# A change to a kernel

A Trainium2 kernel in raw Bass. Each change is traced through the code before it is run; then its result is given, and at the end why.

## The inputs

From the reference program:

~~~python
D_MODEL = 2048
BATCH = 1
SEQ = 256
DEPTH = 1
CHUNK = 64
SB_HEADS = 8
SB_HEAD_DIM = 128
SB_WIDTH = SB_HEADS * SB_HEAD_DIM
SB_QBLOCK = 128
HG_HEADS = 8
HG_KEY_DIM = 128
HG_VAL_DIM = 128
HG_WIDTH = HG_HEADS * HG_KEY_DIM
HG_VWIDTH = HG_HEADS * HG_VAL_DIM
RMS_EPS = 1e-6
PEER_HEADS = 8
PEER_HALF = 128
PEER_QDIM = 2 * PEER_HALF
N_KEYS = 128
N_EXPERTS = N_KEYS * N_KEYS
PEER_TOPK = 16
PEER_TOKBLOCK = 128
DEEPNORM_ALPHA = (2.0 * DEPTH) ** 0.25
DEEPNORM_BETA = (8.0 * DEPTH) ** -0.25
LN_EPS = 1e-5
IN_SIZES = (SB_WIDTH, SB_WIDTH, SB_WIDTH,
            HG_WIDTH, HG_WIDTH, HG_VWIDTH, HG_VWIDTH,
            D_MODEL, D_MODEL)
IN_OFFSETS = tuple(int(v) for v in np.cumsum(IN_SIZES)[:-1])
D_IN = int(sum(IN_SIZES))
kernel_name = "hybrid_sb_hgrn2_peer_deepnorm_block"
_drawn_inputs = setup_inputs
def setup_inputs(seed: int = 0) -> dict:
    key = jax.random.key(seed)
    ks = jax.random.split(key, 20)
    def nrm(k, shape, scale):
        return jax.random.normal(k, shape, jnp.float32) * scale
    L = DEPTH
    return {
        "x": nrm(ks[0], (BATCH, SEQ, D_MODEL), 1.0),
        "c": nrm(ks[1], (BATCH, D_MODEL), 1.0),
        "w_ada": nrm(ks[2], (L, D_MODEL, 6 * D_MODEL), 0.5 * D_MODEL ** -0.5),
        "b_ada": nrm(ks[3], (L, 6 * D_MODEL), 0.01),
        "w_in": nrm(ks[4], (L, D_MODEL, D_IN), D_MODEL ** -0.5),
        "hg_lb_logits": nrm(ks[5], (DEPTH + 1, HG_WIDTH), 0.1),
        "hg_norm_g": 1.0 + nrm(ks[6], (L, HG_VWIDTH), 0.02),
        "w_branch_a": nrm(ks[7], (L, SB_WIDTH, D_MODEL), SB_WIDTH ** -0.5),
        "w_branch_b": nrm(ks[8], (L, HG_VWIDTH, D_MODEL), HG_VWIDTH ** -0.5),
        "w_out": nrm(ks[9], (L, D_MODEL, D_MODEL), DEEPNORM_BETA * D_MODEL ** -0.5),
        "ln1_g": 1.0 + nrm(ks[10], (L, D_MODEL), 0.02),
        "ln1_b": nrm(ks[11], (L, D_MODEL), 0.02),
        "peer_wq": nrm(ks[12], (L, D_MODEL, PEER_HEADS * PEER_QDIM), D_MODEL ** -0.5),
        "peer_subkeys": nrm(ks[13], (L, PEER_HEADS, 2, N_KEYS, PEER_HALF), PEER_HALF ** -0.5),
        "peer_u": nrm(ks[14], (L, N_EXPERTS, D_MODEL), D_MODEL ** -0.5),
        "peer_v": nrm(ks[15], (L, N_EXPERTS, D_MODEL), DEEPNORM_BETA),
        "ln2_g": 1.0 + nrm(ks[16], (L, D_MODEL), 0.02),
        "ln2_b": nrm(ks[17], (L, D_MODEL), 0.02),
    }
def setup_inputs(seed=0):
    import zlib
    import numpy as np
    out = dict(_drawn_inputs(seed))
    spreads = {}
    factors = {'hg_norm_g': 3.181, 'ln2_g': 2.899, 'ln2_b': 2.826}
    for name, (base, spread) in spreads.items():
        noise = np.random.default_rng([zlib.crc32(name.encode()), seed]).standard_normal(out[name].shape)
        drawn = base * np.exp(spread * noise) if base else spread * noise
        out[name] = __import__('jax').numpy.asarray(drawn.astype(out[name].dtype))
    for name, factor in factors.items():
        out[name] = (out[name] * factor).astype(out[name].dtype)
    return out
~~~

## The kernel

This version passes the check below. Parts that the changes do not touch are left out, as marked.

~~~python
import math
from contextlib import ExitStack, contextmanager
import numpy as np
import concourse.bass as bass
from concourse import mybir
F32 = mybir.dt.float32
U32 = mybir.dt.uint32
ALU = mybir.AluOpType
ACT = mybir.ActivationFunctionType
AX_X = mybir.AxisListType.X
ds = bass.ds
P = 128
TOKENS = 256
BLOCKS = TOKENS // P
D_MODEL = 2048
KT = D_MODEL // P
HEADS = 8
HEAD_DIM = 128
COLS = 256
PAIRS = HEADS * HEAD_DIM // COLS
CHUNK = KT * COLS
BRANCH_KT = HEADS * HEAD_DIM // P
LEVELS = 7
ADA_COLS = 4096
# ... lines 25 to 31 stand in the diff
ALPHA = 2.0 ** 0.25
LN_EPS = 1e-5
RMS_EPS = 1e-6
# ... lines 35 to 38 left out
EARLY_STEPS = KT // 2
# ... lines 40 to 48 left out
C_IDENT = 0
C_ONES = C_IDENT + P
C_LATER = C_ONES + P
# ... lines 52 to 58 stand in the diff
    c = np.zeros((P, C_END), np.float32)
    s, t = np.arange(P)[:, None], np.arange(P)[None, :]
    c[:, C_IDENT:C_ONES] = s == t
    c[:, C_ONES:C_LATER] = 1.0
    c[:, C_LATER:C_BEFORE] = s > t
    before = c[:, C_BEFORE:C_LEVELS].reshape(P, 3, P)
    before[:, 0] = s < t
    before[:, 1] = 1.0
    before[:, 2] = s < t
    levels = c[:, C_LEVELS:C_IOTA].reshape(P, 8, P)
    levels[:, 0] = s == t
# ... lines 70 to 76 stand in the diff
class Steps:
    def __init__(self, engine, sem):
        self.engine, self.sem, self.base, self.n = engine, sem, 0, 0
    def step(self, instruction):
        instruction.then_inc(self.sem, 1)
        self.n += 1
    def settle(self):
        self.engine.wait_ge(*self.reached())
    def reached(self):
        return self.sem, self.base + self.n
    def link(self, instruction):
        self.step(instruction)
        self.settle()
    @contextmanager
    def loop(self, count, steps):
        before = self.base + self.n
        with self.engine.Fori(0, count) as i:
            self.base, self.n = i * steps + before, 0
            yield i
# ... lines 96 to 102 stand in the diff
        def sem(name):
            return ctx.enter_context(nc.semaphore(name))
        from_one = []
        def sem1(name):
            from_one.append(sem(name))
            return from_one[-1]
        arena = sb("arena", [P, 7 * CHUNK])
        ring = [arena[:, s * CHUNK:(s + 1) * CHUNK].rearrange("p (k n) -> p k n", k=KT) for s in range(4)]
        ada_slot = [arena[:, (4 + s) * CHUNK:(5 + s) * CHUNK] for s in range(2)]
        early_slot = [arena[:, (4 + s) * CHUNK:(4 + s) * CHUNK + 2 * EARLY_TILES * P].rearrange("p (k n) -> p k n", k=2) for s in range(2)]
        branch_in = arena[:, 6 * CHUNK:7 * CHUNK].rearrange("p (a k t) -> p a k t", a=2, k=BRANCH_KT)
# ... lines 114 to 120 stand in the diff
        buf_b = sb("buf_b", [P, CHUNK])
        merged_t = buf_b[:].rearrange("p (k t) -> p k t", k=KT)
# ... lines 123 to 144 stand in the diff
        lb, lb_rest, norm_col = cols[:, 80:88], cols[:, 88:96], cols[:, 96:104]
        rms_eps = cols[:, 120:121]
        shift1_bias, scale1_bias, one_col = cols[:, 128:144], cols[:, 144:160], cols[:, 160:161]
# ... lines 148 to 159 left out
        spare += 2 * TOPK * GROUP
        gates = mod_rows[:, spare:spare + BLOCKS * SLOTS].rearrange("p (b s) -> p b s", b=BLOCKS)
        spare += BLOCKS * SLOTS
# ... lines 163 to 169 stand in the diff
            at[0] += n
            assert at[0] <= WORK, at[0]
            return work[:, at[0] - n:at[0]]
# ... lines 173 to 188 left out
        sk = part(2048).rearrange("p (c n) -> p c n", c=2 * HEADS)
        pq_t = [part(512) for _ in range(2)]
# ... lines 191 to 193 left out
        onehot = part(512)
# ... lines 195 to 197 left out
        hilo_f, expert_f = part(32), part(32)
        soft_sum = part(1)
        top_i = sb("top_i", [P, 2, TOPK], U32)
        pos = sb("pos", [P, TOPK], U32)
        hilo = sb("hilo", [P, 2, TOPK], U32)
        expert = sb("expert", [P, BLOCKS, SLOTS], U32)
# ... lines 204 to 209 stand in the diff
        s_bias = sem("late_bias_loaded")
        loaded = [sem(f"slot{s}_loaded") for s in range(4)]
        used = [sem1(f"slot{s}_used") for s in range(4)]
        ada_loaded = [sem(f"ada{s}_loaded") for s in range(2)]
        ada_used = [sem1(f"ada{s}_used") for s in range(2)]
        dve_step, act_step = sem("vector_steps"), sem("scalar_steps")
        early_loaded = [sem(f"early{s}_loaded") for s in range(2)]
        early_used = [sem1(f"early{s}_used") for s in range(2)]
        s_ones, s_first_mod = sem("ones_ready"), sem("first_products_summed")
        s_cleared, s_zero, s_sig, s_cond = sem("sums_cleared"), sem("mod_rows_cleared"), sem("cond_exp"), sem("cond_ready")
        s_mod, s_modc, s_h = sem("mod_products"), sem("mod_cols_ready"), sem("h_ready")
# ... lines 221 to 226 left out
        s_cr, s_crr, s_o, s_rs = sem("cross_products"), sem("cross_ready"), sem("o_products"), sem("rstd_ready")
        s_on, s_tr, s_bt = sem("o_normed"), sem("o_transposed"), sem1("hgrn_ready")
        s_ea, s_eb, s_a, s_am, s_bm = sem1("ga_exp"), sem1("gb_exp"), sem("branch_a"), sem1("a_merged"), sem1("b_merged")
        s_mm, s_row, s_mg = sem("mod_row_products"), sem1("mod_rows_ready"), sem1("merged_ready")
        s_xr, s_ln, s_sk = sem("x_rows_loaded"), [sem("ln1_loaded"), sem("ln2_loaded")], sem("subkeys_loaded")
        s_cen = sem("rows_read")
        s_x1, s_mid, s_xq = sem("x_mid_ready"), sem("x_mid_stored"), sem("x_quads_loaded")
        s_mean, s_avg, s_dev, s_spread = sem("quad_means"), sem("row_means"), sem("quad_variances"), sem("row_variances")
        s_y, s_var, s_std, s_xn, s_fin = sem1("out_added"), sem("ln_var"), sem("ln_rstd"), sem("x_normed"), sem("rows_final")
        s_h2, s_h2p, s_h2t = sem("h2_ready"), sem("h2_transposed"), sem("h2t_ready")
# ... lines 237 to 242 stand in the diff
        v_used = [sem1(f"v{s}_used") for s in range(V_RING)]
        s_gel, s_wgt, s_out = sem("gelu_ready"), sem("spread_weights_ready"), sem("out_stored")
        block = ctx.enter_context(nc.Block())
        halves = [slice(0, D_MODEL // 2), slice(D_MODEL // 2, D_MODEL)]
        def wait_alone(engine, sem, value):
            engine.wait_ge(sem, value)
            engine.nop(nofuse=True)
        F_ATTN = (4, 4, 4, 4)
        F_HGRN = tuple(n + m * 2 for n, m in zip(F_ATTN, (1, 1, 1, 0)))
        F_GATE = tuple(n + PAIRS for n in F_HGRN)
# ... lines 253 to 258 stand in the diff
            sp.dma_start(cols[:, 128:160], bias_cols).then_inc(s_cols, 16)
            sp.dma_start(logits, lb_logits).then_inc(s_cols, 16)
            sp.dma_start(norm_col, norm_gain).then_inc(s_cols, 16)
            for g in range(EARLY_STEPS):
                for a in range(2):
                    n = 2 * g + a
                    s = n % 4
                    sp.wait_ge(used[s], 1 + n // 4)
                    sp.dma_start(arena[:, s * CHUNK:(s + 1) * CHUNK], ada_early[n * P:(n + 1) * P, :]).then_inc(loaded[s], 16)
                sp.wait_ge(early_used[g % 2], 1 + g // 2)
# ... lines 269 to 273 left out
            def stream(turns, first, slots, filled):
                with sp.Fori(0, turns) as i:
                    for s in slots:
                        sp.wait_ge(used[s], i + (1 + filled[s]))
                        sp.dma_start(arena[:, s * CHUNK:(s + 1) * CHUNK],
                                     weights[ds((i * len(slots) + first + s) * P, P), :]).then_inc(loaded[s], 16)
# ... lines 280 to 282 left out
            sp.wait_ge(used[1], 1 + F_OUT[1])
            sp.dma_start(xr, x_rows).then_inc(s_xr, 16)
            stream(2, OUT0, range(4), F_OUT)
            sp.wait_ge(s_mg, 1 + GATES)
            sp.dma_start(sk, subkeys_t).then_inc(s_sk, 16)
# ... lines 288 to 303 stand in the diff
                    sp.dma_start(out[a * GROUP:(a + 1) * GROUP, j * QCOLS:(j + 1) * QCOLS],
                                 xo[j * GROUP:(j + 1) * GROUP, a // QUADS, a % QUADS]).then_inc(s_out, 16)
            sp.wait_ge(s_out, 16 * BLOCKS * QUADS * QUADS)
        @block.gpsimd
        def _(pool):
# ... lines 309 to 316 left out
            for g in range(2):
                with pool.Fori(0, KT // 2) as i:
                    for s in range(2):
                        pool.wait_ge(ada_used[s], i + (1 + g * KT // 2))
                        pool.dma_start(ada_slot[s], ada_late[ds((i * 2 + s) * P, P), g * ADA_COLS:(g + 1) * ADA_COLS])\
                            .then_inc(ada_loaded[s], 16)
            for s in range(2):
                pool.wait_ge(ada_used[s], 1 + KT)
            pool.dma_start(ln1, ln_rows[0:2, :].partition_broadcast(P)).then_inc(s_ln[0], 16)
            def gather_row(table, indices, n, e, slots, row_used, row_loaded):
                row = n * TOPK + e
                ring = len(slots)
# ... lines 329 to 340 stand in the diff
                if e == U_RING:
# ... lines 342 to 357 stand in the diff
        @block.scalar
        def _(act_e):
            me = Steps(act_e, act_step)
            run = nc.scalar.activation
            act_e.wait_ge(s_cols, 64)
            run(cond_sig, cond_in, ACT.Exp, scale=-1.0).then_inc(s_sig, 1)
            act_e.wait_ge(s_cond, 1)
            run(logits, logits, ACT.Exp).then_inc(s_sig, 1)
            act_e.wait_ge(s_x, 16)
            act_e.wait_ge(s_modc, 1)
# ... lines 368 to 451 left out
            with me.loop(2, 0) as i:
                for s in range(4):
# ... lines 454 to 458 left out
                    act_e.wait_ge(s_sd, i * 4 + (s + 1))
                    run(soft, soft, ACT.Exp).then_inc(s_se, 1)
            def soft_exp(n):
                act_e.wait_ge(s_sd, n)
                run(soft, soft, ACT.Exp).then_inc(s_se, 1)
            def gelu(n):
                act_e.wait_ge(u_used[U_RING - 1], n * (TOPK // U_RING) + (1 + TOPK // U_RING))
                run(gel, act, ACT.Gelu).then_inc(s_gel, 1)
            def rstd_of_groups(turn, first, last):
# ... lines 468 to 484 stand in the diff
        LEVEL_BANKS = (3, 5, 0, 3)
        @block.tensor
        def _(pe):
            mm = nc.tensor.matmul
# ... lines 489 to 501 left out
            for g in range(EARLY_STEPS):
# ... lines 503 to 507 left out
                for k in range(2):
                    pe.wait_ge(s_h, 2 * g + k + 1)
                    for c in range(EARLY_TILES):
                        first, end = g == 0 and k == 0, g == EARLY_STEPS - 1 and k == 1
# ... lines 512 to 674 left out
            def weigh_row(n, e):
                row = n * TOPK + e
                g = e // QUADS
                pe.wait_ge(v_loaded[row % V_RING], 16 * (row // V_RING + 1))
                for j in range(QUADS):
                    last = mm(ps[j * GROUP:(j + 1) * GROUP, n // HEADS * QUADS + g, :], spread_w[n % 2][:, e, :],
                              v_slot[row % V_RING][:, j * QCOLS:(j + 1) * QCOLS],
                              start=n % HEADS == 0 and e % QUADS == 0, stop=False, skip_group_check=True)
                last.then_inc(v_used[row % V_RING], 1)
# ... lines 684 to 688 left out
            def means(turn, groups):
                mean_of_quads(turn, groups, 0, q_mv[:, :, 0], s_mean, s_avg)
            def variances(turn, groups):
# ... lines 692 to 708 stand in the diff
        @block.vector
        def _(dve):
            me = Steps(dve, dve_step)
# ... lines 712 to 728 left out
            for g in range(EARLY_STEPS):
# ... lines 730 to 732 left out
                for a in range(2):
# ... lines 734 to 737 left out
                    for r in range(KT // 2):
                        factor = cond[:, a * KT // 2 + r:a * KT // 2 + r + 1]
                        if a == 0 and r == 0:
                            row = v.tensor_scalar(total, tile[:, r], factor, None, ALU.mult)
                        else:
                            row = v.scalar_tensor_tensor(out=total, in0=tile[:, r], scalar=factor, in1=total, op0=ALU.mult, op1=ALU.add)
# ... lines 744 to 752 left out
            for pair in range(PAIRS):
# ... lines 754 to 756 left out
                for h in range(2):
                    last = v.scalar_tensor_tensor(out=a_pen[:, h], in0=a_exp[:, h], scalar=-1.0, in1=before, op0=ALU.mult, op1=ALU.mult)
# ... lines 759 to 763 left out
                for h in range(2):
                    last = v.tensor_tensor(a_w[:, h], a_w[:, h], before, ALU.mult)
# ... lines 766 to 776 left out
            with me.loop(PAIRS, 9) as i:
# ... lines 778 to 795 left out
                for n in range(LEVELS):
# ... lines 797 to 801 left out
                    last = v.tensor_tensor(d[:, :, 1], c[:, :, 1], end, ALU.subtract)
# ... lines 803 to 810 left out
                for n in range(LEVELS):
# ... lines 812 to 815 left out
                    last = v.tensor_tensor(d[:, :, 1], d[:, :, 1], query[:, :, 1], ALU.mult)
# ... lines 817 to 834 left out
                for h in range(2):
                    w = slice(h * 256, (h + 1) * 256)
                    last = v.scalar_tensor_tensor(out=g_t[:, w], in0=ps[:, 7, w], scalar=norm_col[:, ds(i * 2 + h, 1)],
# ... lines 838 to 875 left out
            for i in range(2):
                for s in range(4):
# ... lines 878 to 880 left out
                    for b in range(BLOCKS):
                        last = v.scalar_tensor_tensor(out=y[:, b], in0=gate1[:, c], scalar=1.0, in1=ps[:, s, b * COLS:(b + 1) * COLS],
# ... lines 883 to 940 left out
            def choice(b, h, source, scores_ready=None, scores_read=None):
                n = b * HEADS + h
                if scores_ready is not None:
                    wait_alone(dve, *scores_ready)
                values, indices = [top_v[:, c] for c in range(2)], [top_i[:, c] for c in range(2)]
                left = [rest[:, c] for c in range(2)]
                best8(values, source)
                strike(values, indices, source, left)
                next8(values, indices, left, scores_read)
                yield
                me.step(v.tensor_copy(top_if, top_i[:]))
                me.step(v.tensor_tensor(cand, spread(top_v[:, 0], TOPK), top_v[:, 1].unsqueeze(1).to_broadcast([P, TOPK, TOPK]), ALU.add))
                wait_alone(dve, *me.reached())
                pairs, pairs_left = [cand.rearrange("p a c -> p (a c)")], [onehot[:, 0:256]]
                best8([best], pairs)
                strike([best], [pos[:]], pairs, pairs_left)
                yield
                next8([best], [pos[:]], pairs_left)
                v.tensor_scalar(soft, best, best[:, 0:1], None, ALU.subtract).then_inc(s_sd, 1)
                me.step(v.tensor_scalar(hilo[:, 0], pos[:], 4, None, ALU.logical_shift_right))
                me.link(v.tensor_scalar(hilo[:, 1], pos[:], 15, None, ALU.bitwise_and))
                me.link(v.tensor_copy(hilo_f, hilo[:].rearrange("p c k -> p (c k)")))
                me.link(v.tensor_tensor(onehot.rearrange("p (k a) -> p k a", a=TOPK), spread(hilo_f, 2 * TOPK),
                                        iota.unsqueeze(1).to_broadcast([P, 2 * TOPK, TOPK]), ALU.is_equal))
                yield
                for c in range(2):
# ... lines 967 to 975 stand in the diff
                me.link(v.tensor_reduce(soft_sum, soft, AX_X, ALU.add))
# ... lines 977 to 987 stand in the diff
                    for g in range(QUADS):
                        last = v.tensor_copy(target(k, g), source(k, g))
# ... lines 990 to 992 left out
            def experts_to_quads(b, heads):
                grouped = expert_q[:, b, :].rearrange("p (h g q) -> p h g q", h=HEADS, g=QUADS)
                by_slot = expert[:, b, :].rearrange("p (h k q) -> p h k q", h=HEADS, k=QUADS)
                to_quads(lambda k, g: grouped[k * GROUP:(k + 1) * GROUP, heads, g, :],
                         lambda k, g: by_slot[g * GROUP:(g + 1) * GROUP, heads, k, :]).then_inc(s_exq, 1)
# ... lines 998 to 1013 stand in the diff
                    dve.wait_ge(v_used[row % V_RING], 2 + row // V_RING)
                    me.link(v.tensor_tensor(xo[:, b, g], ps[:, a, :], gate2q, ALU.mult))
                    me.link(v.scalar_tensor_tensor(out=xo[:, b, g], in0=xq[:, b, g], scalar=ALPHA, in1=xo[:, b, g], op0=ALU.mult, op1=ALU.add))
# ... lines 1017 to 1022 left out
            def squares_about_mean(turn, groups):
                own = slice(groups[0], groups[-1] + 1)
# ... lines 1025 to 1029 left out
                v.tensor_tensor(q_dev[:, own], q_dev[:, own], q_mv[:, own, 1], ALU.add).then_inc(s_dev, 1)
            def finish_group(turn, a):
                rows = xo[:, a // QUADS, a % QUADS]
                dve.wait_ge(s_ln[1], 16 * QUADS)
                me.link(v.scalar_tensor_tensor(out=rows, in0=rows, scalar=q_mean[:, a:a + 1], in1=ln2q[:, 0], op0=ALU.subtract, op1=ALU.mult))
                dve.wait_ge(s_std, BLOCKS + turn + 1)
                v.scalar_tensor_tensor(out=rows, in0=rows, scalar=q_rstd[:, a:a + 1], in1=ln2q[:, 1], op0=ALU.mult, op1=ALU.add)\
# ... lines 1037 to 1046 stand in the diff
                    yield
            ROWS_IN_QUERY = (0, 2, 2, 2, 2, 2, 3, 3)
            row = 0
            for h in range(HEADS):
                for _ in choice(0, h, [ps[:, 2 + h % 2, c * P:(c + 1) * P] for c in range(2)], (s_ks, h + 1), (s_top, h + 2)):
                    pass
# ... lines 1053 to 1076 stand in the diff
                for _ in add_to_rows(1 + g, [QUADS + g]):
                    pass
                squares_about_mean(1 + g, [QUADS + g])
                finish_group(1 + g, QUADS + g)
def kernel(x, c, w_ada, b_ada, w_in, hg_lb_logits, hg_norm_g, w_branch_a, w_branch_b, w_out,
# ... lines 1082 to 1084 left out
    def f32(a):
        return np.asarray(a)
# ... lines 1087 to 1098 left out
        return np.stack(roles, axis=1).reshape(-1, P, CHUNK)
# ... lines 1100 to 1102 left out
    arrays = {
# ... lines 1104 to 1113 left out
        "lb_logits": f32(hg_lb_logits).reshape(2, HEADS, HEAD_DIM).transpose(2, 0, 1),
        "norm_gain": f32(hg_norm_g)[0].reshape(HEADS, HEAD_DIM).T,
        "ln_rows": np.stack([f32(a)[0] for a in (ln1_g, ln1_b, ln2_g, ln2_b)]),
# ... lines 1117 to 1122 stand in the diff
    args = [nc.dram_tensor(n, a.shape, F32, kind="ExternalInput").ap() for n, a in arrays.items()]
    out = nc.dram_tensor("out", (TOKENS, D_MODEL), F32, kind="ExternalOutput").ap()
    x_mid = nc.dram_tensor("x_mid", (TOKENS, D_MODEL), F32, kind="Internal").ap()
# ... lines 1126 to 1128 left out
~~~

## The check

Each version is built for the chip and then run in the instruction-level simulator with its race detector on. The run must end, and the outputs must be finite and agree with the reference within bounds. A version can fail by a data race, a semaphore race, a deadlock, NaN or inf, wrong values, a read of memory that it has not written, or a refusal by the build. The simulator fills memory that was never written with NaN and refuses most reads of bytes that still belong to an earlier tile.

## Change 1, to the kernel above

~~~diff
--- before.py
+++ after.py
@@ -25,7 +25,13 @@
 TOPK = 16
 SLOTS = HEADS * TOPK
 N_KEYS = 128
-U_RING, V_RING = 4, 8
+U_RING, V_RING = 4, 6
+DENSE = 32
+FIRST_DENSE = N_KEYS - DENSE
+GATHERED = FIRST_DENSE * N_KEYS
+BATCH = 512 // DENSE
+BATCHES = TOKENS // BATCH
+MASKS = 8
 QUADS = 4
 GROUP = P // QUADS
 QCOLS = D_MODEL // QUADS
@@ -52,7 +58,7 @@
 C_BEFORE = C_LATER + P
 C_LEVELS = C_BEFORE + 3 * P
 C_IOTA = C_LEVELS + 8 * P
-C_SAME = C_IOTA + TOPK
+C_SAME = C_IOTA + N_KEYS
 C_MEAN = C_SAME + GROUP
 C_END = C_MEAN + P
 def constants():
@@ -70,7 +76,7 @@
     for n in range(LEVELS):
         half = 1 << n
         levels[:, n + 1] = (s // (2 * half) == t // (2 * half)) & (s // half % 2 == 0) & (t // half % 2 == 1)
-    c[:, C_IOTA:C_SAME] = np.arange(TOPK)
+    c[:, C_IOTA:C_SAME] = np.arange(N_KEYS)
     c[:, C_SAME:C_MEAN] = s % GROUP == t[:, :GROUP]
     c[:, C_MEAN:C_END] = (s % GROUP == t % GROUP) / QUADS
     return c
@@ -96,7 +102,7 @@
             assert self.n == steps, (self.n, steps)
         self.base, self.n = before + count * steps, 0
 def block_kernel(nc, consts, x_rows, x_t, cond_cols, ada_early, ada_late, bias_cols, bias_late, w_early, weights, lb_logits, norm_gain,
-                 ln_rows, subkeys_t, expert_u, expert_v, x_mid, out):
+                 ln_rows, subkeys_t, expert_u, expert_v, dense_u, x_mid, out):
     with ExitStack() as ctx:
         def sb(name, shape, dt=F32):
             return ctx.enter_context(nc.sbuf_tensor(name, shape, dt))
@@ -114,7 +120,6 @@
         attn_t, hgrn_t = branch_in[:, 0], branch_in[:, 1]
         h2_t = arena[:, 6 * CHUNK:7 * CHUNK].rearrange("p (k t) -> p k t", k=KT)
         ln1 = arena[:, 4 * CHUNK:5 * CHUNK].rearrange("p (a n) -> p a n", a=2)
-        ln2q = arena[:, 6 * CHUNK:6 * CHUNK + 2 * QCOLS].rearrange("p (a c) -> p a c", a=2)
         buf_a = sb("buf_a", [P, CHUNK])
         h_t = buf_a[:].rearrange("p (k t) -> p k t", k=KT)
         xr = buf_a[:].rearrange("p (b n) -> p b n", b=BLOCKS)
@@ -123,22 +128,29 @@
         qk_t = buf_b[:].rearrange("p (i c h t) -> p i c h t", i=PAIRS, c=2, h=2)
         decay = buf_b[:].rearrange("p (l m t) -> p l m t", l=8, m=4)
         h2 = buf_b[:].rearrange("p (b n) -> p b n", b=BLOCKS)
-        xq = buf_a[:].rearrange("p (b g c) -> p b g c", b=BLOCKS, g=QUADS)
+        xq = arena[:, 6 * CHUNK:7 * CHUNK].rearrange("p (b g c) -> p b g c", b=BLOCKS, g=QUADS)
         xo = buf_b[:].rearrange("p (b g c) -> p b g c", b=BLOCKS, g=QUADS)
         mod_rows = sb("mod_rows", [P, 4 * D_MODEL])
         gate1, shift2, scale2 = (mod_rows[:, n * D_MODEL:(n + 1) * D_MODEL] for n in range(3))
         gate2q = mod_rows[:, 3 * D_MODEL:3 * D_MODEL + QCOLS]
         row = D_MODEL
         u_slot = [arena[:, s * row:(s + 1) * row] for s in (4, 5, 6, 7)]
-        v_slot = [arena[:, s * row:(s + 1) * row] for s in (8, 9, 10, 11)] + [shift2, scale2]\
-            + [arena[:, s * row:(s + 1) * row] for s in (0, 1)]
+        v_slot = [arena[:, s * row:(s + 1) * row] for s in (8, 9, 10, 11)] + [shift2, scale2]
+        dense_slot = [arena[:, s * row:(s + 1) * row] for s in (2, 3)]
+        dense_act = [buf_a[:].rearrange("p (a t) -> p a t", t=TOKENS), arena[:, 0:CHUNK].rearrange("p (a t) -> p a t", t=TOKENS)]
         late_scores = gate1.rearrange("p (c n) -> p c n", c=2 * HEADS)
+        col_mask = gate1[:, 0:MASKS * N_KEYS].rearrange("p (r n) -> p r n", r=MASKS)
+        row_mask = [gate1[:, MASKS * N_KEYS + n * 512:MASKS * N_KEYS + (n + 1) * 512].rearrange("p (t a) -> p t a", t=BATCH) for n in range(2)]
+        ln2q = gate1[:, 0:2 * QCOLS].rearrange("p (a c) -> p a c", a=2)
         cst = sb("cst", [P, C_END])
         ident, ones = cst[:, C_IDENT:C_ONES], cst[:, C_ONES:C_LATER]
         later = cst[:, C_LATER:C_BEFORE]
         before = cst[:, C_BEFORE:C_LEVELS]
         level_mask = cst[:, C_LEVELS:C_IOTA]
-        iota, same_token, mean_quads = cst[:, C_IOTA:C_SAME], cst[:, C_SAME:C_MEAN], cst[:, C_MEAN:C_END]
+        keys, iota, same_token, mean_quads = cst[:, C_IOTA:C_SAME], cst[:, C_IOTA:C_IOTA + TOPK], cst[:, C_SAME:C_MEAN], cst[:, C_MEAN:C_END]
+        halves_of = cst[:, C_LATER:C_LATER + 2 * BLOCKS * SLOTS].rearrange("p (c b s) -> p c b s", c=2, b=BLOCKS)
+        by_slot = cst[:, C_LATER + 2 * BLOCKS * SLOTS:C_IOTA].rearrange("p (n t) -> p n t", n=4)
+        row_t, minus_col_t, gate_t, minus_gate_t = (by_slot[:, n] for n in range(4))
         cols = sb("cols", [P, 162])
         cond_in, cond_sig, cond = cols[:, 0:16], cols[:, 16:32], cols[:, 32:48]
         shift1, scale1 = cols[:, 48:64], cols[:, 64:80]
@@ -163,7 +175,7 @@
         quad = mod_rows[:, spare:spare + BLOCKS * QUADS * 14].rearrange("p (a n) -> p a n", a=BLOCKS * QUADS)
         q_stats, q_mv, q_mean, q_dev = quad[:, :, 0:6], quad[:, :, 6:8], quad[:, :, 8], quad[:, :, 9]
         q_rstd, q_log = quad[:, :, 10], quad[:, :, 11]
-        WORK = 5332
+        WORK = 4864
         work = sb("work", [P, WORK])
         at = [0]
         def part(n):
@@ -204,6 +216,10 @@
         late = pq_t[0][:, 0:256].rearrange("p (c n) -> p c n", c=2)
         act, gel, wgt = part(TOPK), part(TOPK), part(TOPK)
         wgt_q = part(TOPK)
+        gates_left = part(BLOCKS * SLOTS).rearrange("p (b s) -> p b s", b=BLOCKS)
+        col_t = part(TOKENS)
+        distance = [pq_t[1][:, n * N_KEYS:(n + 1) * N_KEYS] for n in range(2)]
+        products = [xr[:, 1], sk.rearrange("p c n -> p (c n)")]
         expert_q = sb("expert_q", [P, BLOCKS, SLOTS], U32)
         ps = ctx.enter_context(nc.psum_tensor("ps", [P, 8, 512], F32))
         s_const, s_x, s_cols = sem("const_loaded"), sem("x_loaded"), sem("cols_loaded")
@@ -237,6 +253,11 @@
         s_pq, s_ks, s_top, s_late = sem("pq_ready"), sem("key_scores"), sem1("scores_read"), sem1("late_scores_kept")
         s_sd, s_se, s_ex, s_gt = sem("soft_in"), sem("soft_exp"), sem("experts_ready"), sem("gates_ready")
         s_exq = sem("experts_in_quads")
+        dense_loaded = [sem(f"dense{s}_loaded") for s in range(2)]
+        dense_used = [sem1(f"dense{s}_used") for s in range(2)]
+        s_dact, s_tok, s_slot = sem("dense_act_ready"), sem("choice_transposed"), sem("choice_by_slot")
+        s_col, s_colv, s_rowm, s_gmm, s_dw = sem("col_masks_act"), sem("col_masks_dve"), sem("row_masks"), sem("gate_products"), sem("dense_weights")
+        s_dv = sem("dense_v_added")
         u_loaded = [sem(f"u{s}_loaded") for s in range(U_RING)]
         u_used = [sem1(f"u{s}_used") for s in range(U_RING)]
         v_loaded = [sem(f"v{s}_loaded") for s in range(V_RING)]
@@ -253,6 +274,21 @@
         F_OUT = tuple(n + m * GATES for n, m in zip(F_GATE, (1, 1, 1, 0)))
         F_QUERY = tuple(n + 2 for n in F_OUT)
         F_END = tuple(n + m * 4 for n, m in zip(F_QUERY, (1, 1, 0, 0)))
+        EARLY_DENSE = 4
+        FIRST_MASKS = 6
+        late_steps = [(n, e) for n in range(1, 6) for e in range(1, TOPK, 2)]
+        dense_steps = [(n, e) for n in range(1, 6) for e in range(TOPK)]
+        mask_steps = [(n, e) for n in range(FIRST_MASKS, HEADS + 1) for e in range(TOPK)]
+        v_steps = [(n, e) for n in range(HEADS + 2, 2 * HEADS - 1) for e in range(TOPK)]
+        def shares(steps, first, last):
+            count = last - first
+            return {step: range(first + i * count // len(steps), first + (i + 1) * count // len(steps)) for i, step in enumerate(steps)}
+        DENSE_U_AT = shares(dense_steps, 4 * EARLY_DENSE, 4 * DENSE)
+        DENSE_V_AT = shares(v_steps, 0, 4 * DENSE)
+        TOKENS_AT = {(FIRST_MASKS + t * 3 // BATCH // TOPK, t * 3 // BATCH % TOPK): [] for t in range(TOKENS)}
+        for t in range(TOKENS):
+            TOKENS_AT[FIRST_MASKS + t * 3 // BATCH // TOPK, t * 3 // BATCH % TOPK].append(t)
+        SOFT_AT = {late_steps[5 * h + 3]: [h] for h in range(HEADS)}
         @block.sync
         def _(sp):
             sp.dma_start(cols[:, 0:16], cond_cols).then_inc(s_cols, 16)
@@ -288,16 +324,23 @@
             stream(4, QUERY0, range(2), F_QUERY)
             for s in range(2):
                 sp.wait_ge(used[s], 1 + F_END[s])
+            for a in range(DENSE):
+                sp.wait_ge(dense_used[a % 2], 1 + a // 2)
+                sp.dma_start(dense_slot[a % 2], dense_u[a * P:(a + 1) * P, :]).then_inc(dense_loaded[a % 2], 16)
+            sp.wait_ge(s_mid, 16 * BLOCKS)
+            for s in range(2):
+                sp.wait_ge(dense_used[s], 1 + DENSE // 2)
+            for j in range(QUADS):
+                sp.dma_start(xq[j * GROUP:(j + 1) * GROUP].rearrange("t b g c -> t (b g) c"),
+                             x_mid.rearrange("(a t) (j c) -> j t a c", t=GROUP, j=QUADS)[j]).then_inc(s_xq, 16)
+            for a in range(DENSE, 2 * DENSE):
+                sp.wait_ge(dense_used[a % 2], 1 + a // 2)
+                sp.dma_start(dense_slot[a % 2], expert_v[GATHERED + (a - DENSE) * P:GATHERED + (a - DENSE + 1) * P, :])\
+                    .then_inc(dense_loaded[a % 2], 16)
+            sp.wait_ge(s_gmm, TOKENS)
             for j in range(QUADS):
                 sp.dma_start(ln2q[j * GROUP:(j + 1) * GROUP], ln_rows[2:4, j * QCOLS:(j + 1) * QCOLS].partition_broadcast(GROUP))\
                     .then_inc(s_ln[1], 16)
-            for b in range(BLOCKS):
-                sp.wait_ge(s_x1, b + 1)
-                sp.dma_start(x_mid[b * P:(b + 1) * P, :], xr[:, b]).then_inc(s_mid, 16)
-            sp.wait_ge(s_mid, 16 * BLOCKS)
-            for j in range(QUADS):
-                sp.dma_start(xq[j * GROUP:(j + 1) * GROUP].rearrange("t b g c -> t (b g) c"),
-                             x_mid.rearrange("(a t) (j c) -> j t a c", t=GROUP, j=QUADS)[j]).then_inc(s_xq, 16)
             for a in range(BLOCKS * QUADS):
                 sp.wait_ge(s_fin, a + 1)
                 for j in range(QUADS):
@@ -329,12 +372,16 @@
                 wait_alone(pool, row_used[row % ring], 1 + row // ring)
                 column = n % HEADS * TOPK + e
                 pool.indirect_dma_start(slots[row % ring], None, table,
-                                        bass.IndirectOffsetOnAxis(ap=indices[:, n // HEADS, column:column + 1], axis=0))\
+                                        bass.IndirectOffsetOnAxis(ap=indices[:, n // HEADS, column:column + 1], axis=0),
+                                        bounds_check=GATHERED - 1, oob_is_err=False)\
                     .then_inc(row_loaded[row % ring], 16)
             def gather_u(n, e):
                 gather_row(expert_u, expert, n, e, u_slot, u_used, u_loaded)
             def gather_v(n, e):
                 gather_row(expert_v, expert_q, n, e, v_slot, v_used, v_loaded)
+            for b in range(BLOCKS):
+                pool.wait_ge(s_x1, b + 1)
+                pool.dma_start(x_mid[b * P:(b + 1) * P, :], xr[:, b]).then_inc(s_mid, 16)
             wait_alone(pool, s_ex, 1)
             for e in range(TOPK):
                 gather_u(0, e)
@@ -342,16 +389,13 @@
                     wait_alone(pool, s_exq, 1)
                 if e >= U_RING and e % 2:
                     gather_v(0, (e - U_RING) // 2)
-            wait_alone(pool, used[0], 1 + F_END[0])
-            for e in range(V_RING - 2, V_RING):
-                gather_v(0, e)
             for n in range(1, BLOCKS * HEADS):
                 wait_alone(pool, s_ex, n + 1)
                 for e in range(TOPK):
                     gather_u(n, e)
                     if e == 0 and n in (2, HEADS + 1):
                         wait_alone(pool, s_exq, 2 + n // HEADS)
-                    if n > 1 or e >= V_RING:
+                    if n > 1 or e >= (TOPK - U_RING) // 2:
                         gather_v(n - 1, e)
             for e in range(TOPK):
                 gather_v(BLOCKS * HEADS - 1, e)
@@ -468,17 +512,47 @@
                 act_e.wait_ge(s_spread, turn + 1)
                 me.link(run(q_log[:, first:last], ps[:, first:last, 1], ACT.Ln, bias=ln_eps))
                 run(q_rstd[:, first:last], q_log[:, first:last], ACT.Exp, scale=-0.5).then_inc(s_std, 1)
-            with me.loop(HEADS, 0) as i:
-                gelu(i)
-                nc.scalar.preload_act_table_set("natural_log_exp_and_others")
-                soft_exp(i + (HEADS + 1))
-                nc.scalar.preload_act_table_set("gelu_and_others")
-            gelu(HEADS)
-            nc.scalar.preload_act_table_set("natural_log_exp_and_others")
-            rstd_of_groups(0, 0, QUADS)
-            nc.scalar.preload_act_table_set("gelu_and_others")
-            with me.loop(HEADS - 1, 0) as i:
-                gelu(i + (HEADS + 1))
+            def dense_gelu(a):
+                act_e.wait_ge(dense_used[a % 2], 2 + a // 2)
+                run(dense_act[a // 16][:, a % 16, :], ps[:, 4 + a % 2, 0:TOKENS], ACT.Gelu).then_inc(s_dact, 1)
+            def choice_by_slot(b):
+                t = slice(b * P, (b + 1) * P)
+                act_e.wait_ge(s_tok, b + 1)
+                run(row_t[:, t], ps[:, 6, 0:P], ACT.Copy)
+                run(col_t[:, t], ps[:, 6, P:2 * P], ACT.Copy)
+                run(minus_col_t[:, t], ps[:, 6, P:2 * P], ACT.Copy, scale=-1.0)
+                run(gate_t[:, t], ps[:, 6, 2 * P:3 * P], ACT.Copy)
+                run(minus_gate_t[:, t], ps[:, 6, 2 * P:3 * P], ACT.Copy, scale=-1.0).then_inc(s_slot, 1)
+            def mask_cols(t):
+                if t >= MASKS:
+                    act_e.wait_ge(s_gmm, t - MASKS + 1)
+                act_e.wait_ge(s_slot, t // P + 1)
+                me.link(run(distance[t // 2 % 2], keys, ACT.Abs, bias=minus_col_t[:, t:t + 1]))
+                run(col_mask[:, t % MASKS], distance[t // 2 % 2], ACT.Relu, bias=gate_t[:, t:t + 1], scale=minus_gate_t[:, t:t + 1])\
+                    .then_inc(s_col, 1)
+            for n in range(BLOCKS * HEADS):
+                for e in range(TOPK):
+                    for h in SOFT_AT.get((n, e), ()):
+                        nc.scalar.preload_act_table_set("natural_log_exp_and_others")
+                        soft_exp(HEADS + h + 1)
+                        nc.scalar.preload_act_table_set("gelu_and_others")
+                    if n == FIRST_MASKS and e == 0:
+                        for b in range(BLOCKS):
+                            choice_by_slot(b)
+                    for a in DENSE_U_AT.get((n, e), ()):
+                        if a % 4 == 3:
+                            dense_gelu(a // 4)
+                    for t in TOKENS_AT.get((n, e), ()):
+                        if t % 2 == 0:
+                            mask_cols(t)
+                    if n == BLOCKS * HEADS - 1 and e == 13:
+                        nc.scalar.preload_act_table_set("natural_log_exp_and_others")
+                        rstd_of_groups(0, 0, QUADS)
+                        nc.scalar.preload_act_table_set("gelu_and_others")
+                if n == 0:
+                    for a in range(EARLY_DENSE):
+                        dense_gelu(a)
+                gelu(n)
             nc.scalar.preload_act_table_set("natural_log_exp_and_others")
             for g in range(QUADS):
                 rstd_of_groups(1 + g, QUADS + g, QUADS + g + 1)
@@ -692,17 +766,74 @@
                 mean_of_quads(turn, groups, 1, q_dev, s_dev, s_spread)
             pe.wait_ge(s_top, 1 + HEADS)
             pe.wait_ge(s_late, 1 + HEADS)
-            for n in range(BLOCKS * HEADS):
-                pe.wait_ge(s_wgt, n + 1)
+            def dense_u_piece(i):
+                a, q = i // 4, i % 4
+                if q == 0:
+                    pe.wait_ge(dense_loaded[a % 2], 16 * (a // 2 + 1))
+                    if a > 1:
+                        pe.wait_ge(s_dact, a - 1)
+                tile = dense_slot[a % 2].rearrange("p (k j) -> p k j", k=KT)
+                for k in range(4 * q, 4 * q + 4):
+                    last = mm(ps[:, 4 + a % 2, 0:TOKENS], tile[:, k, :], h2_t[:, k, :], start=k == 0, stop=k == KT - 1)
+                if q == 3:
+                    last.then_inc(dense_used[a % 2], 1)
+            def dense_v_piece(i):
+                a, q = i // 4, i % 4
+                t = DENSE + a
+                if q == 0:
+                    pe.wait_ge(dense_loaded[t % 2], 16 * (t // 2 + 1))
+                for r in range(2 * q, 2 * q + 2):
+                    for j in range(QUADS):
+                        last = mm(ps[j * GROUP:(j + 1) * GROUP, r, :], dense_act[a // 16][:, a % 16, r * GROUP:(r + 1) * GROUP],
+                                  dense_slot[t % 2][:, j * QCOLS:(j + 1) * QCOLS], start=False, stop=False, skip_group_check=True)
+                if i == 4 * DENSE - 1:
+                    last.then_inc(s_dv, 1)
+                elif q == 3:
+                    last.then_inc(dense_used[t % 2], 1)
+            def transpose_choice(b):
+                if b:
+                    pe.wait_ge(s_slot, b)
+                for c in range(2):
+                    nc.tensor.transpose(ps[:, 6, c * P:(c + 1) * P], halves_of[:, c, b, :], ident)
+                nc.tensor.transpose(ps[:, 6, 2 * P:3 * P], gates[:, b, :], ident).then_inc(s_tok, 1)
+            def spread_gates(t):
+                i = t // BATCH
+                if t % BATCH == 0:
+                    pe.wait_ge(s_rowm, i + 1)
+                    if i > 1:
+                        pe.wait_ge(s_dw, i - 1)
+                if t % 2 == 0:
+                    pe.wait_ge(s_col, t // 2 + 1)
+                else:
+                    pe.wait_ge(s_colv, t // 2 + 1)
+                mm(ps[:, 6 + i % 2, t % BATCH * DENSE:(t % BATCH + 1) * DENSE], col_mask[:, t % MASKS], row_mask[i % 2][:, t % BATCH, :],
+                   start=True, stop=True, skip_group_check=True).then_inc(s_gmm, 1)
+            for i in range(4 * EARLY_DENSE):
+                dense_u_piece(i)
+            for n in range(1, BLOCKS * HEADS + 1):
+                pe.wait_ge(s_wgt, n)
+                if n == FIRST_MASKS:
+                    pe.wait_ge(s_gt, BLOCKS * HEADS)
+                    for b in range(BLOCKS):
+                        transpose_choice(b)
+                    pe.wait_ge(s_slot, BLOCKS)
+                if n == HEADS + 1:
+                    pe.wait_ge(s_dw, BATCHES)
                 for e in range(TOPK):
-                    weigh_row(n, e)
-                    if n == HEADS and e == 6:
+                    weigh_row(n - 1, e)
+                    for i in DENSE_U_AT.get((n, e), ()):
+                        dense_u_piece(i)
+                    for t in TOKENS_AT.get((n, e), ()):
+                        spread_gates(t)
+                    for i in DENSE_V_AT.get((n, e), ()):
+                        dense_v_piece(i)
+                    if n == BLOCKS * HEADS - 1 and e == 6:
                         means(0, range(QUADS))
-                    if n == HEADS and e == 12:
+                    if n == BLOCKS * HEADS - 1 and e == 12:
                         variances(0, range(QUADS))
-                    if n == BLOCKS * HEADS - 1 and e >= QUADS and e % QUADS == 1:
+                    if n == BLOCKS * HEADS and e >= QUADS and e % QUADS == 1:
                         means(e // QUADS, [QUADS + e // QUADS - 1])
-                    if n == BLOCKS * HEADS - 1 and e >= QUADS and e % QUADS == 3:
+                    if n == BLOCKS * HEADS and e >= QUADS and e % QUADS == 3:
                         variances(e // QUADS, [QUADS + e // QUADS - 1])
             means(QUADS, [BLOCKS * QUADS - 1])
             variances(QUADS, [BLOCKS * QUADS - 1])
@@ -967,9 +1098,10 @@
                     half = onehot[:, c * 256:(c + 1) * 256].rearrange("p (k a) -> p k a", a=TOPK)
                     me.step(v.tensor_tensor(half, half, top_if[:, c].unsqueeze(1).to_broadcast([P, TOPK, TOPK]), ALU.mult))
                 me.settle()
-                me.link(v.tensor_reduce(expert_f, onehot.rearrange("p (k a) -> p k a", a=TOPK), AX_X, ALU.add))
-                me.link(v.scalar_tensor_tensor(out=expert_f[:, 0:TOPK], in0=expert_f[:, 0:TOPK], scalar=float(N_KEYS),
-                                               in1=expert_f[:, TOPK:], op0=ALU.mult, op1=ALU.add))
+                own = slice(h * TOPK, (h + 1) * TOPK)
+                me.link(v.tensor_reduce(halves_of[:, :, b, own], onehot.rearrange("p (c k a) -> p c k a", c=2, a=TOPK), AX_X, ALU.add))
+                me.link(v.scalar_tensor_tensor(out=expert_f[:, 0:TOPK], in0=halves_of[:, 0, b, own], scalar=float(N_KEYS),
+                                               in1=halves_of[:, 1, b, own], op0=ALU.mult, op1=ALU.add))
                 v.tensor_copy(expert[:, b, h * TOPK:(h + 1) * TOPK], expert_f[:, 0:TOPK]).then_inc(s_ex, 1)
                 yield
                 dve.wait_ge(s_se, n + 1)
@@ -977,11 +1109,15 @@
                 me.link(v.reciprocal(soft_sum, soft_sum))
                 v.tensor_scalar(gates[:, b, h * TOPK:(h + 1) * TOPK], soft, soft_sum, None, ALU.mult).then_inc(s_gt, 1)
                 dve.wait_ge(s_gt, n + 1)
+                me.link(v.scalar_tensor_tensor(out=gates_left[:, b, own], in0=halves_of[:, 0, b, own], scalar=float(FIRST_DENSE),
+                                               in1=gates[:, b, own], op0=ALU.is_lt, op1=ALU.mult))
             def reduce_row(n, e):
                 row = n * TOPK + e
                 s = row % U_RING
+                if row:
+                    dve.wait_ge(u_used[(row - 1) % U_RING], 2 + (row - 1) // U_RING)
                 dve.wait_ge(u_loaded[s], 16 * (row // U_RING + 1))
-                v.tensor_tensor_reduce(out=u_slot[s], in0=u_slot[s], in1=h2[:, n // HEADS], scale=1.0, scalar=0.0,
+                v.tensor_tensor_reduce(out=products[n > 0], in0=u_slot[s], in1=h2[:, n // HEADS], scale=1.0, scalar=0.0,
                                        op0=ALU.mult, op1=ALU.add, accum_out=act[:, e:e + 1]).then_inc(u_used[s], 1)
             def to_quads(target, source):
                 for k in range(QUADS):
@@ -998,16 +1134,18 @@
             def weigh(n):
                 dve.wait_ge(s_gel, n + 1)
                 h = n % HEADS
-                me.link(v.tensor_tensor(wgt, gel, gates[:, n // HEADS, h * TOPK:(h + 1) * TOPK], ALU.mult))
+                me.link(v.tensor_tensor(wgt, gel, gates_left[:, n // HEADS, h * TOPK:(h + 1) * TOPK], ALU.mult))
                 me.link(to_quads(lambda k, g: wgt_q[k * GROUP:(k + 1) * GROUP, g * QUADS:(g + 1) * QUADS],
                                  lambda k, g: wgt[g * GROUP:(g + 1) * GROUP, k * QUADS:(k + 1) * QUADS]))
                 if n > 1:
-                    dve.wait_ge(v_used[V_RING - 1], 1 + (n - 1) * TOPK // V_RING)
+                    row = (n - 1) * TOPK - 1
+                    dve.wait_ge(v_used[row % V_RING], 2 + row // V_RING)
                 v.tensor_tensor(spread_w[n % 2], same_token.unsqueeze(1).to_broadcast([P, TOPK, GROUP]),
                                 wgt_q.unsqueeze(2).to_broadcast([P, TOPK, GROUP]), ALU.mult).then_inc(s_wgt, 1)
                 dve.wait_ge(s_wgt, n + 1)
             def add_to_rows(turn, groups):
                 dve.wait_ge(s_xq, 16 * QUADS)
+                dve.wait_ge(s_dv, 1)
                 for a in groups:
                     b, g = a // QUADS, a % QUADS
                     row = (b * HEADS + HEADS - 1) * TOPK + (g + 1) * QUADS - 1
@@ -1037,10 +1175,10 @@
                     .then_inc(s_fin, 1)
             def block0_rows():
                 yield from add_to_rows(0, range(QUADS))
-                for _ in range(6):
+                for _ in range(4):
                     yield
                 squares_about_mean(0, range(QUADS))
-                for _ in range(7):
+                for _ in range(5):
                     yield
                 for g in range(QUADS):
                     finish_group(0, g)
@@ -1053,24 +1191,78 @@
                 if h == 0:
                     dve.wait_ge(s_ex, 1)
                     experts_to_quads(0, slice(0, 1))
+                if h == 1:
+                    dve.wait_ge(s_mid, 16 * BLOCKS)
                 for _ in range(ROWS_IN_QUERY[h]):
                     reduce_row(0, row)
                     row += 1
             dve.wait_ge(s_ex, HEADS)
             experts_to_quads(0, slice(1, HEADS))
             weigh(0)
+            def mask_rows(i):
+                dve.wait_ge(s_slot, BLOCKS)
+                if i > 1:
+                    dve.wait_ge(s_gmm, (i - 1) * BATCH)
+                v.tensor_tensor(row_mask[i % 2], keys[:, FIRST_DENSE:N_KEYS].unsqueeze(1).to_broadcast([P, BATCH, DENSE]),
+                                row_t[:, i * BATCH:(i + 1) * BATCH].unsqueeze(2).to_broadcast([P, BATCH, DENSE]), ALU.is_equal).then_inc(s_rowm, 1)
+            def mask_cols(t):
+                if t >= MASKS:
+                    dve.wait_ge(s_gmm, t - MASKS + 1)
+                dve.wait_ge(s_slot, t // P + 1)
+                v.tensor_scalar(col_mask[:, t % MASKS], keys, col_t[:, t:t + 1], gate_t[:, t:t + 1], ALU.is_equal, ALU.mult).then_inc(s_colv, 1)
+            def weigh_dense(i):
+                dve.wait_ge(s_dact, DENSE)
+                dve.wait_ge(s_gmm, (i + 1) * BATCH)
+                spread_gates = ps[:, 6 + i % 2, :].rearrange("p (t a) -> p a t", t=BATCH)
+                for r in range(DENSE // 16):
+                    own = dense_act[r][:, :, i * BATCH:(i + 1) * BATCH]
+                    last = v.tensor_tensor(own, own, spread_gates[:, r * 16:(r + 1) * 16, :], ALU.mult)
+                    if r < DENSE // 16 - 1:
+                        me.step(last)
+                last.then_inc(s_dw, 1)
+            def late_choices():
+                before = None
+                for h in range(HEADS):
+                    pieces = choice(1, h, [late_scores[:, h * 2 + c, :] for c in range(2)])
+                    for _ in range(2):
+                        next(pieces)
+                        if before is not None:
+                            next(before, None)
+                            before = None
+                        yield
+                    for _ in range(2):
+                        next(pieces)
+                        yield
+                    yield
+                    before = pieces
+                next(before, None)
+            late = late_choices()
             block0 = block0_rows()
             for n in range(1, BLOCKS * HEADS):
-                side = choice(1, n - 1, [late_scores[:, (n - 1) * 2 + c, :] for c in range(2)]) if n <= HEADS else block0
                 for e in range(TOPK):
                     reduce_row(n, e)
-                    if n == HEADS and e == 12:
-                        dve.wait_ge(s_ex, BLOCKS * HEADS)
-                        experts_to_quads(1, slice(0, HEADS))
-                    elif e % 3 == 2 and n < HEADS or e % 2 and n == HEADS or n > HEADS:
-                        next(side, None)
-                if n <= HEADS:
-                    for _ in side:
+                    if (n, e) in late_steps:
+                        next(late, None)
+                    if (n, e) in mask_steps:
+                        step = mask_steps.index((n, e))
+                        if step % 3 == 0:
+                            mask_rows(step // 3)
+                        for t in TOKENS_AT.get((n, e), ()):
+                            if t % 2:
+                                mask_cols(t)
+                        if step >= 5 and step % 3 == 2:
+                            weigh_dense(step // 3 - 1)
+                    if n == BLOCKS * HEADS - 1:
+                        next(block0, None)
+                if n == 5:
+                    for _ in late:
+                        pass
+                    dve.wait_ge(s_ex, BLOCKS * HEADS)
+                    experts_to_quads(1, slice(0, HEADS))
+                if n == HEADS:
+                    weigh_dense(BATCHES - 1)
+                if n == BLOCKS * HEADS - 1:
+                    for _ in block0:
                         pass
                 weigh(n)
             for g in range(QUADS):
@@ -1117,6 +1309,7 @@
         "subkeys_t": f32(peer_subkeys)[0].reshape(2 * HEADS, N_KEYS, P).transpose(2, 0, 1),
         "expert_u": f32(peer_u)[0],
         "expert_v": f32(peer_v)[0],
+        "dense_u": f32(peer_u)[0, GATHERED:].reshape(DENSE, N_KEYS, KT, P).transpose(0, 3, 2, 1).reshape(DENSE * P, D_MODEL),
     }
     nc = bacc.Bacc("TRN2", target_bir_lowering=False, num_devices=1)
     arrays = {n: np.ascontiguousarray(a) for n, a in arrays.items()}
~~~

### Trace

1. The diff, hunk by hunk.
- Constants: `V_RING` 8 to 6, `DENSE = 32`, `GATHERED = 12288`, `BATCH = 16`, `BATCHES = 16`, `MASKS = 8`; the iota widens from 16 to 128 columns.
- Buffers: `xq` moves to arena chunk 6, `ln2q` and the masks to `gate1`, dense slots to arena rows 2 and 3, dense activations to `buf_a` and arena chunk 0, `halves_of`/`by_slot` over the constant masks. `WORK` becomes 4864.
- Semaphores: dense, token, mask and gate-product ones.
- SP: dense loads, `xq`, dense V, `ln2q`. Pool: `x_mid` store, bounds check, new V order.
- ACT, PE, DVE: dense products, masks, late choices, moved block 0 tail.

2. Space. `cst` grows by 112 columns, 448 bytes; `WORK` falls by 468 columns, 1872 bytes. The total shrinks. The work parts lose `junk`-like space only if unseen lines permit; `part` asserts at most `WORK`, and added parts are 256 + 256. Hidden parts decide the total, so nothing printed contradicts it.

3. Constant overlay. `C_LATER` = 256, `C_BEFORE` = 384, `C_LEVELS` = 768, `C_IOTA` = 1792. `halves_of` takes 2·2·128 = 512 columns, 256 to 767. `by_slot` takes 768 to 1791, 1024 = 4·256. It fits exactly. Is a mask still read? `later`, `before` and levels serve the branches, which end before the queries; `choice(0,0)` waits `s_ks`, far later in the chain.

4. Arena map. Rows of 2048: chunk 0 = rows 0,1; chunk 1 = rows 2,3; U slots rows 4 to 7; V slots rows 8 to 11; chunk 6 = rows 12,13, `h2_t`. Dense slots use rows 2,3, which is ring slot 1. SP waits `used[0]` and `used[1]` at 1+F_END before the first dense load. `dense_act[1]` is chunk 0, ring slot 0, written by `dense_gelu(16)`, after PE read dense slots, after SP's wait on both. Closed.

5. `dense_act[0]` is `buf_a`, which is `xr`. Its first write follows `dense_used[0] >= 2`. Who still reads `xr`? The pool stores it to `x_mid`; `products[0] = xr[:, 1]` is written by DVE for n = 0, after `dve.wait_ge(s_mid, 32)` at h = 1. `ROWS_IN_QUERY[0]` = 0, so no row precedes that wait. But `dense_gelu` on ACT stands after the `n == 0` loop and before `gelu(0)`. `dense_gelu(0)` writes `buf_a` tokens 0..255 of column group 0, thus `xr[:,0]`, elements 0 to 255; a = 3 reaches 1023. Does ACT order against the x_mid store? PE dense pieces wait `s_late >= 9`, and `s_late` is ACT's copy of late scores, which the hidden ACT lines place in its query loop. PE waits `s_top >= 1 + HEADS`; `(s_top, h + 2)` is incremented by `next8` of choice h, so value 9 follows choice(0,7), after DVE passed `s_mid`. Closed transitively.

6. `products[0]` is `xr[:,1]`, columns 2048 to 4095 of `buf_a`, that is dense a = 8 to 15. Their gelus start at i = 16 onward, a = 4 to 7 in `xr[:,0]`, a = 8 later. Row 0 reductions end before `weigh(0)`, `s_wgt` = 1, which PE awaits at n = 1 before those pieces. Closed. `products[1]` is `sk`: is `sk` still read by PE at n = 1? Its key scores finish before choice(0,7). `late_scores` is a copy in `gate1`, rows of 2048 columns. Closed.

7. `gate1` overlay: masks take 8·128 = 1024 plus 2·512 = 2048 columns, over `late_scores`. Mask writes begin at n = 6 on DVE in order, after `for _ in late` at n = 5. ACT's mask waits `s_slot`, which follows `s_tok`, which follows `s_gt >= 16`. The late choices had read the scores by then. `ln2q` waits `s_gmm >= 256`; it uses columns 0 to 1023, `col_mask`. Closed.

8. Late generator. `late_steps` has 5·8 = 40 entries; five yields per head: two, two, one. `SOFT_AT` uses step 5h+3. In `choice`, the yields are: after `strike`, after pair strike, after onehot, after expert, then the tail waits `s_se >= n+1`. `soft` is produced in piece 3, at late step 5h+2. ACT's `soft_exp` for h at step 5h+3 waits `s_sd`, and DVE awaits `s_se` at step 5(h+1). Between, ACT must not wait on something DVE gives later: `dense_gelu` waits PE, which waits `s_wgt`. ACT at (n,e) of step 5h+3 has passed only `gelu(n-1)`. Fine. The last tail comes at the end of n = 5, before `weigh(5)`, needing soft_exp(h=7) at step 38, (5,13), before ACT's `gelu(5)`. Closed.

9. PE shares. `dense_u_piece` at (n,e) for n = 1..5 follows `s_wgt >= n`, given by `weigh(n-1)`, which needs `gelu(n-1)`. PE n = 1, e = 0 starts piece 16: a = 4, waits `dense_loaded[0] >= 48` and `s_dact >= 3`, satisfied by the early gelus. SP's a = 4 load waits `dense_used[0] >= 3`: initial 1, plus a = 0 and 2. Closed. ACT at n runs `dense_gelu` before `gelu(n)`; the PE pieces of loop n need `s_wgt` = n, from `weigh(n-1)`, after `gelu(n-1)`. No cycle. In loop n PE also needs V rows n-1.

10. V gathers. Pool during n = 0: e = 5,7,9,11,13,15 gathers (e-4)//2 = 0 to 5. At n = 1 it starts at e >= 6: row 6 waits `v_used[0] >= 2`, by `weigh_row(0,0)`, PE n = 1, needing `s_wgt` 1. Fine. Slots 4,5 are `shift2, scale2`, last read for h2. Closed by h2 readiness.

11. Bounds check with skipped rows: a skipped row leaves the slot's old bytes. U slots hold arena rows 4 to 7, earlier weights or `xr`; finite. V slots rows 8 to 11 are ada and `ln1` bytes; finite. Gates for skipped slots are zero through `gates_left`, so finite × 0 = 0. But U slots were formerly overwritten by the product; now `products` takes it, so growth is avoided. GELU of a stale dot product is finite. Closed.

12. `reduce_row` waits on `u_used[(row-1)%4] >= 2+(row-1)//4`: initial 1, row 0 gives 2. Matches. That orders product writes. The first, row 0, after `s_mid`. The switch to `sk` is clean. `weigh(n)` wait: row = (n-1)·16-1, n = 2 gives 15, slot 3, value 4: rows 3, 9, 15 give 1+3 = 4. Exact.

13. PSUM. Rows accumulate in banks 0 to 3 (block 0), 4 to 7 (block 1). Dense U uses 4,5, gates 6,7, until n = 9, when PE starts weigh row (8,0). `s_dw >= 16` guards 6,7; bank 4,5 gelus are read before `s_dact` 32, which `weigh_dense` awaits. Bank 6 transposes: 384 columns; `s_slot >= 2` precedes gates. Mask batch i rewrites bank after `s_dw >= i-1`. `start=True` for 16 disjoint column sets clears bits but keeps data. Closed.

14. Dense V adds to all eight banks with start=False at n = 10 to 14. Banks 4 to 7 per g: `weigh_row(n,e)` starts bank 4+g at row (8,4g), e % 4 == 0, in PE n = 9, before n = 10. The output for r is rows r·32, quads j; columns j·512: matches `(a t)`. Partition groups agree with quadrants.

15. Does the DVE read banks 0 to 3 while PE writes? `add_to_rows` waits `s_dv` at n = 15; PE's dense V ends n = 14. The PE V rows in n = 15 write banks 4 to 7. Means use which bank? For turn 0: banks 0 to 3, after the DVE read them via `s_mean`. ACT's rstd at n = 15, e = 13, before `gelu(15)`: PE variances at its n = 15, e = 12 need `s_wgt` 15, from `weigh(14)`. DVE block 0: 1 add yield count: the hidden adds plus 4 plus 5 yields within 16 steps; `finish_group` waits `s_std`, or drains before `weigh(15)`. ACT does not need `weigh(15)`. No cycle.

16. Mask timing cycle. DVE (6,0) runs `mask_rows(0)`, waiting `s_slot` 2. ACT `choice_by_slot` stands at n = 6 after `gelu(5)`; PE n = 6 waits `s_wgt` 6 from `weigh(5)`, done. TOKENS_AT: step = 3t//16. Batch i covers tokens 16i..16i+15, steps 3i to 3i+2. DVE at step 3i+5 waits `s_gmm >= 16(i+1)`, where PE must finish batch i in steps to 3i+2. PE at loop n needs `s_wgt` n, already given before DVE loop n; PE lags none. PE also needs V rows gathered: row (n-1,e) gathered after U (n,e), with U slot freed by DVE row (n,e-4). DVE's `weigh_dense` at (n,e) waits for PE at tokens of step at most current minus 3: fine. For odd t in the present step, DVE waits `s_gmm >= t-7`: token t-8 sits at step at least one earlier; PE reaching it requires V at the earlier step, gathered since the pool can run through row U(n,e) whose slot frees at e-4. No cycle. PE also needs ACT even masks: ACT's `mask_cols` waits `s_gmm`, `s_slot` and its own step. Column mask `t-8` odd spacing: same engine. Closed.

17. `distance` reuses `pq_t[1]`, two alternate slots on ACT: t = 4 rewrites the slot read at t = 0; in between linked ops on ACT wait only their own steps. The Relu of t = 0 is not in `act_step`. Slot 0 at t = 4 versus Relu t = 0: is its completion observed? Even t = 8 waits `s_gmm >= 1`, but t = 4 waits nothing of `s_col`. ScalarE is strict FIFO. The Abs at t = 2 was waited for complete and sits behind Relu 0 in FIFO, so Relu 0 finished. Closed by the linked step.

18. `dense_u` as stationary: layout row a·128+p, columns k·128+j; yields u·h2 for expert j. `xq` over `h2_t` (chunk 6) loads after `dense_used >= 17` on both slots, PE's last reads. Last dense U a = 30, 31 give 1+16. Closed. `s_mid` is now counted from pool; the deadlock question: SP waits after dense loads, fine. `dense_used` in V: a = 32 needs 17; the last piece increments `s_dv` instead, and a = 63 needs `dense_used[1] >= 32`, met by t = 61. Closed.

19. `weigh_dense` for i waits `s_dact` 32 at step 5 of n = 6; `DENSE_U_AT` ends n = 5. Dense V waits no `s_dw`, but PE had `s_dw >= 16` at n = 9. Gates for dense: `is_equal` of the keys 96..127 with `row_t`; `row_t` partition is slot, as `spread_gates` contracts over slots. Correct. ACT's Relu(gate − gate·|d|) is zero for |d| ≥ 1 and gate at 0, as gate > 0.

20. Forecast. No failing line emerges. The riskiest access is `dense_act[0]` over `xr`, closed by `s_mid` before choice(0,1)'s rows and `s_top >= 1 + HEADS` on PE. Residual risk lies in `gates_left`, linked before `weigh`, and in hidden work layout. A pass is expected.

Verdict before the run: it passes the check (chance of passing: 77 in 100).

### Result

The version passed the check. It also gave the right result on a Trainium2 chip.

## Why change 1 passed

A near version failed with a data race:

~~~text
RaceCondition: Single-core race (core 0)
WRITE(buf_a) without proper synchronization with prior op WRITE(buf_a) which is DVE instruction #633, but this WRITE is only synchronized with DVE instructions through #632.
Prior Instruction I-10193 : DVE TENSOR_TENSOR_REDUCE wait:S[u0_loaded]>=16 out=[dt.float32@buf_a_set+2048:[[4096, 128], [1, 2048]], dt.float32@work_set+4257:[[4864, 128], [1, 1]]] in=[dt.float32@arena_set+8192:[[28672, 128], [1, 2048]], dt.float32@buf_b_set:[[4096, 128], [1, 2048]], 0, 1] isa_opcode=174 verify=True op_name=TENSOR_TENSOR_REDUCE rd1_en=True subdim=0 shape=CustomDveShape.TTSS imm2=0.0 row=1 perf_max=0 stateful=False 
[cut]
~~~

From that version to this one:

~~~diff
--- before.py
+++ after.py
@@ -1115,4 +1115,6 @@
                 row = n * TOPK + e
                 s = row % U_RING
+                if row:
+                    dve.wait_ge(u_used[(row - 1) % U_RING], 2 + (row - 1) // U_RING)
                 dve.wait_ge(u_loaded[s], 16 * (row // U_RING + 1))
                 v.tensor_tensor_reduce(out=products[n > 0], in0=u_slot[s], in1=h2[:, n // HEADS], scale=1.0, scalar=0.0,
~~~

The easiest place to break was `reduce_row`. Before the change each `tensor_tensor_reduce` wrote its product in place, `out=u_slot[s]`, so neighbouring rows wrote different slots. Now `out=products[n > 0]` makes all rows of n = 0 write `xr[:, 1]` and all later rows write the `sk` bytes. Two consecutive DVE instructions therefore write the same 2048 columns, and `u_loaded[s]` orders neither with the other.

The added `dve.wait_ge(u_used[(row - 1) % U_RING], 2 + (row - 1) // U_RING)` orders them. `u_used` starts at 1, so row 1 waits for 2 on slot 0, row 4 for 2 on slot 3, and row 255 for 65 on slot 2. Each value is reached exactly when the preceding reduction completes.

The near version lacks that wait. Its message names I-10193 with `u0_loaded>=16`, input at arena 8192 (slot 0) and output at `buf_a` + 2048: row 0. The later write is synchronized through #632, not #633. It is cut off, and is likely row 1.

The deciding rule comes from the message: on the DVE, program order does not by itself order two writes. The Trainium skill (VectorE, the DRAIN) warns only about a same-engine read after a write. No printed line reads the product, so harm on a chip is unlikely; the near version was not run there.

The trace in hindsight. The forecast was right. Step 12 decided it: it recounted the `u_used` wait and found that it orders the product writes, though step 20 ranked `dense_act[0]` over `xr` as riskier. Steps 8 and 11 contain false words. Step 8: "after `strike`" for the first yield; it stands after `next8(values, indices, left, scores_read)`. Step 11: "earlier weights or `xr`"; arena rows 4 to 7 are ring slots 2 and 3, while `xr` is `buf_a`. Steps 2, 5, 6 and 15 rest partly on left-out lines: the work parts, `next8`, the late-score copies and the yields of `add_to_rows`. The pass settles for the checker the work space, the reuse of `xr` and `sk`, and the absence of a deadlock in block 0's tail.

To carry over. When a change redirects an instruction's discarded output from rotating slots to one shared buffer, check that each write waits on the completion of the preceding write, even on the same engine, and recount that wait from the semaphore's start value.
